# A change to a kernel

A Trainium2 kernel in Tile for eight cores. Each change is traced through the code before it is run; then its result is given, and at the end why.

## The inputs

From the reference program:

~~~python
D_MODEL = 1024
BATCH = 1
SEQ = 512
DEPTH = 1
HEAD_DIM = 64
D_MIX = D_MODEL
NSA_WIDTH = D_MIX // 2
NSA_HEADS = NSA_WIDTH // HEAD_DIM
NSA_KV_HEADS = 2
NSA_GQA = NSA_HEADS // NSA_KV_HEADS
KV_WIDTH = NSA_KV_HEADS * HEAD_DIM
CMP_BLOCK = 32
CMP_STRIDE = 16
CMP_HIDDEN = 2 * HEAD_DIM
SEL_BLOCK = 64
SEL_TOPK = 16
WINDOW = 512
Q_BLOCK = 64
N_BRANCH = 3
RWKV_WIDTH = D_MIX - NSA_WIDTH
RWKV_HEADS = RWKV_WIDTH // HEAD_DIM
DECAY_LORA = 64
AAA_LORA = 64
GATE_LORA = 128
D_FF = 4 * D_MODEL
RMS_EPS = 1e-6
GN_EPS = HEAD_DIM * 1e-5
NEG_BIG = -1e30
FORCED_SCORE = 1e6
NSA_SIZES = (NSA_WIDTH,) + (KV_WIDTH,) * 6 + (NSA_HEADS * N_BRANCH,)
RWKV_SIZES = (RWKV_WIDTH,) * 3 + (DECAY_LORA, AAA_LORA, GATE_LORA)
NSA_COLS = sum(NSA_SIZES)
RWKV_COLS = sum(RWKV_SIZES)
D_IN_PROJ = NSA_COLS + RWKV_COLS
kernel_name = 'hybrid_nsa_rwkv7_layer'
_first_inputs = setup_float32
_narrow_inputs = setup_float32
~~~

The reference program's inputs, by name, type and shape, before any split over the cores:

~~~text
x: bfloat16 [1, 512, 1024]
ln_mix_g: bfloat16 [1, 1024]
w_in: bfloat16 [1, 1024, 3096]
nsa_gate_b: bfloat16 [1, 24]
q_norm_g: bfloat16 [1, 64]
kc_norm_g: bfloat16 [1, 64]
ks_norm_g: bfloat16 [1, 64]
kw_norm_g: bfloat16 [1, 64]
cmp_k_pos: bfloat16 [1, 32, 64]
cmp_k_w1: bfloat16 [1, 2048, 128]
cmp_k_w2: bfloat16 [1, 128, 64]
cmp_v_pos: bfloat16 [1, 32, 64]
cmp_v_w1: bfloat16 [1, 2048, 128]
cmp_v_w2: bfloat16 [1, 128, 64]
rwkv_mu: bfloat16 [1, 1792]
rwkv_w0: bfloat16 [1, 512]
rwkv_w2: bfloat16 [1, 64, 512]
rwkv_a0: bfloat16 [1, 512]
rwkv_a2: bfloat16 [1, 64, 512]
rwkv_g2: bfloat16 [1, 128, 512]
rwkv_k_k: bfloat16 [1, 512]
rwkv_k_a: bfloat16 [1, 512]
rwkv_r_k: bfloat16 [1, 8, 64]
rwkv_lnx_w: bfloat16 [1, 512]
rwkv_lnx_b: bfloat16 [1, 512]
w_out: bfloat16 [1, 1024, 1024]
ln_ffn_g: bfloat16 [1, 1024]
w_ff1: bfloat16 [1, 1024, 4096]
w_ff2: bfloat16 [1, 4096, 1024]
~~~

## The kernel

This version passes the check below. Parts that the changes do not touch are left out, as marked.

~~~python
import numpy as np
import ml_dtypes
import concourse.bass as bass
from concourse import mybir
F32 = mybir.dt.float32
BF = mybir.dt.bfloat16
AF = mybir.ActivationFunctionType
OP = mybir.AluOpType
AX = mybir.AxisListType
T = 512
D = 1024
C1 = -0.5 * float(np.exp(-0.5))
NEG = -1.0e30
EIGHT = ("core_a", "core_b", "hbm")
def input_shard_spec():
    return {
        "nsa_gate_b": (None, EIGHT),
        "rwkv_w0": (None, EIGHT),
        "rwkv_a0": (None, EIGHT),
        "rwkv_w2": (None, None, EIGHT),
        "rwkv_a2": (None, None, EIGHT),
        "rwkv_g2": (None, None, EIGHT),
# ... lines 23 to 59 left out
def kernel(tc, ins, outs):
# ... lines 61 to 75 left out
    ):
        def bank(tag, bufs, dt=F32, p=128, f=512):
            return ps.tile([p, f], dt, name=tag, tag=tag, bufs=bufs)
        def mm(**kw):
            return bank("mm", 4, **kw)
        def cb(**kw):
            return bank("cb", 4, **kw)
        cst = keep.tile([128, 1152], BF, name="cst")
        tab = keep.tile([128, 640], F32, name="tab")
        valid = keep.tile([128, 4, 32], BF, name="valid")
# ... lines 86 to 93 left out
        wo = keep.tile([128, 8, 1024], BF, name="wo")
        f1 = keep.tile([128, 8, 2048], BF, name="f1")
        f2 = keep.tile([128, 16, 1024], BF, name="f2")
        xres = keep.tile([128, 1024], BF, name="xres")
        mine = keep.tile([128, 2, 4, 128], BF, name="mine")
        va = keep.tile([128, 8], F32, name="va")
        vec = keep.tile([128, 46], F32, name="vec")
        eps = keep.tile([128, 4], F32, name="eps")
        zer = keep.tile([128, 128], BF, name="zer")
        nc.gpsimd.memset(zer[:], 0.0)
        onesb = keep.tile([128, 4], BF, name="onesb")
        nc.gpsimd.memset(onesb[:], 1.0)
        onesf = keep.tile([128, 64], F32, name="onesf")
# ... lines 107 to 113 left out
        warm = sb.tile([128, 512], BF, name="warm", tag="sqy")
        nc.gpsimd.memset(warm[:], 0.5)
        xt_ = [pr.tile([128, 1024], BF, name="x", tag="x", bufs=4) for _ in range(4)]
        xd = ins["x"][0].rearrange("(t p) d -> p t d", p=128)
        gbc = pr.tile([128, 1024], BF, name="gbc")
        wi = ins["w_in"][0].rearrange("(k p) c -> p k c", p=128)
        w_lo = pr.tile([128, 8, 128], BF, name="w_lo")
        w_xg = pr.tile([128, 8, 128], BF, name="w_xg")
        w_kq = pr.tile([128, 8, 2, 64], BF, name="w_kq")
        w_vr = pr.tile([128, 8, 2, 64], BF, name="w_vr")
        w_ks = sb.tile([128, 8, 2, 64], BF, name="w_ks")
        w_kv = sb.tile([128, 8, 2, 64], BF, name="w_kv")
        w_tm = sb.tile([128, 8, 131], BF, name="w_tm")
        R0 = 1304
        ra = pr.tile([8, 128], BF, name="ra")
        rb_ = sb.tile([46, 128], BF, name="rb")
# ... lines 130 to 152 left out
        w2d = sb.tile([128, 2, 64], BF, name="w2d")
        nc.gpsimd.dma_start(out=w2d[0:64, 0, :], in_=ins["rwkv_w2"][0])
        nc.gpsimd.dma_start(out=w2d[64:128, 0, :], in_=ins["rwkv_a2"][0])
        g2 = sb.tile([128, 64], BF, name="g2")
# ... lines 157 to 162 left out
        cw1 = sb.tile([128, 2, 16, 128], BF, name="cw1")
        cw2 = sb.tile([128, 2, 64], BF, name="cw2")
# ... lines 165 to 169 left out
        gb = sb.tile([128, 3], BF, name="gb")
# ... lines 171 to 180 left out
        ss = sb.tile([128, 4], F32, name="ss")
        rsd = sb.tile([128, 4], F32, name="rsd")
        xT = sb.tile([128, 8, 512], BF, name="xT")
        junk = pr.tile([128, 1024], BF, name="junk", bufs=1)
        ENG = mybir.EngineType
        b13 = []
        def proj_tiles2(p, parts, toks):
            for o, ws in parts:
                for t in toks:
                    i = t % 2
                    for k in range(8):
                        for p0, w in ws:
                            m = w.shape[-1]
                            nc.tensor.matmul(p[p0 : p0 + m, o + i * 128 : o + i * 128 + 128], lhsT=w[:, k, :], rhs=xT[:, k, t * 128 : t * 128 + 128], start=(k == 0), stop=(k == 7))
        def proj13(hf, toks):
            proj_tiles2(b13[hf], ((0, [(0, w_lo)]), (256, [(0, w_kq[:].rearrange("p k a c -> p k (a c)"))])), toks)
# ... lines 197 to 226 left out
        omu = keep.tile([128, 4], F32, name="omu")
        nc.vector.tensor_scalar(out=omu[:], in0=va[:, 0:4], scalar1=-1.0, scalar2=1.0, op0=OP.mult, op1=OP.add)
        gs = keep.tile([128, 4], F32, name="gs")
# ... lines 230 to 232 left out
        hb = keep.tile([128, 2], F32, name="hb")
# ... lines 234 to 238 left out
        def rdma(**kw):
            i1 = nc.gpsimd.dma_start(**kw)
            tc.add_manual_dep(i1.ins, last_pow.ins.name, nosync(), reason="after the norms")
# ... lines 242 to 251 left out
        for nm, pool in (("z3", pr), ("z4", pr), ("z1", sb), ("z2", sb)):
            zs[nm] = pool.tile([128, 512], F32, name=nm)
        bnd = pr.tile([128, 4], F32, name="bnd")
        def shift_mix(p, n0, n, rows, j, nm, prev=None):
            z = zs[nm][rows]
            nc.scalar.activation(z[:, n0 : n0 + n], p, AF.Identity, scale=omu[rows, j : j + 1])
            nc.vector.scalar_tensor_tensor(out=z[:, n0 + 1 : n0 + n], in0=p[:, 0 : n - 1], scalar=va[rows, j : j + 1], in1=z[:, n0 + 1 : n0 + n], op0=OP.mult, op1=OP.add)
            if prev is not None:
                nc.vector.scalar_tensor_tensor(out=z[:, n0 : n0 + 1], in0=prev, scalar=va[rows, j : j + 1], in1=z[:, n0 : n0 + 1], op0=OP.mult, op1=OP.add)
            return z[:, n0 : n0 + n]
        f32t = lambda nm, p=128, pool=pr: pool.tile([p, 512], F32, name=nm)
        lo = pr.tile([128, 512], BF, name="lo")
        thw, tha, e2, ea = (f32t(n) for n in ("thw", "tha", "e2", "ea"))
        gf, tg_ = tha, zs["z4"]
        sg = sb.tile([128, 512], BF, name="sg")
        ones = pr.tile([128, 256], F32, name="ones")
        nc.gpsimd.memset(ones[:], 1.0)
        Ls = pr.tile([128, 513], F32, name="Ls")
        nc.gpsimd.memset(Ls[:, 0:1], 0.0)
        wst = sb.tile([64, 4], F32, name="wst")
        sqk = pr.tile([128, 512], BF, name="sqk")
        ssk = pr.tile([128, 4], F32, name="ssk")
        rsk = pr.tile([128, 4], F32, name="rsk")
        bk = sb.tile([128, 4, 128], BF, name="bk")
        ar = sb.tile([128, 4, 2, 128], BF, name="ar")
        vb = pr.tile([128, 512], BF, name="vb")
        vt = sb.tile([128, 4, 64], BF, name="vt")
        bkt = sb.tile([128, 4, 128], BF, name="bkt")
        tanhs = []
        c4 = lambda ap: ap.rearrange("p (c t) -> p c t", t=128)
        def window(ap, n):
            return bass.AP(tensor=ap.tensor, offset=ap.offset, ap=[list(ap.ap[0]), [128, 2], [1, n]])
        d1 = pr.tile([128, 4, 129], F32, name="d1")
        qf = sb.tile([128, 512], F32, name="qf")
# ... lines 286 to 304 left out
        def head_a2(hf):
            s = 256 * hf
            cs = slice(2 * hf, 2 * hf + 2)
            psk = cb()
            for i in range(2):
                nc.tensor.matmul(psk[:, i : i + 1], lhsT=sqk[0:64, s + i * 128 : s + i * 128 + 128], rhs=pairones[0:64, 0:1], start=True, stop=True)
            nc.vector.tensor_scalar(out=ssk[:, cs], in0=psk[:, 0:2], scalar1=1e-24, scalar2=None, op0=OP.max)
            nc.gpsimd.tensor_tensor(out=rsk[:, cs], in0=ssk[:, cs], in1=eps[:, 2:4], op=OP.pow)
        prks = {}
        def head_b1(hf):
            s = 256 * hf
            hs = slice(s, s + 256)
            cs = slice(2 * hf, 2 * hf + 2)
            z1 = zs["z1"][:, hs]
            dg = pr.tile([128, 2, 128], F32, name="dg", bufs=2)
            nc.vector.tensor_tensor(out=dg[:], in0=ident.unsqueeze(1).broadcast_to([128, 2, 128]), in1=rsk[:, cs].unsqueeze(2).broadcast_to([128, 2, 128]), op=OP.mult)
            prk = cb()
            nc.tensor.matmul(prk[0:64, 0:256], lhsT=onesf[:], rhs=dg[:].rearrange("p a t -> p (a t)"), start=True, stop=True)
            prks[hf] = prk
        def head_b2(hf):
# ... lines 325 to 329 left out
            nc.vector.tensor_tensor_scan(out=Ls[:, 1 + s : 257 + s], data0=thw[:, hs], data1=ones[:], initial=Ls[:, s : s + 1] if hf else 0.0, op0=OP.add, op1=OP.add)
            mid = c4(Ls[:, 1 + s : 257 + s])[:, :, 63:64]
            nc.vector.tensor_tensor(out=d1[:, cs, :], in0=window(Ls[:, s : s + 257], 129), in1=mid.broadcast_to([128, 2, 129]), op=OP.subtract)
            nc.scalar.activation(e2[:, hs], d1[:, cs, 1:129], AF.Exp, scale=-C1)
# ... lines 334 to 337 left out
            nc.vector.scalar_tensor_tensor(out=z1[0:64], in0=z1[0:64], scalar=va[0:64, 4:5], in1=prk[0:64, 0:256], op0=OP.mult, op1=OP.mult)
            nc.vector.tensor_tensor(out=bk[:, cs], in0=c4(z1), in1=c4(gf[:, hs]), op=OP.mult)
            nc.vector.scalar_tensor_tensor(out=ar[0:64, cs, 0, :], in0=c4(z1[0:64]), scalar=-1.0, in1=c4(ea[0:64, hs]), op0=OP.mult, op1=OP.mult)
            nc.vector.tensor_copy(ar[64:128, cs, 0, :], ar[0:64, cs, 0, :])
        def r_part(hf):
            s = 256 * hf
            hs = slice(s, s + 256)
            cs = slice(2 * hf, 2 * hf + 2)
            z2 = zs["z2"][:, hs]
            nc.vector.tensor_tensor(out=ar[64:128, cs, 1, :], in0=c4(z2[64:128]), in1=c4(ea[64:128, hs]), op=OP.mult)
            nc.scalar.copy(ar[0:64, cs, 1, :], ar[64:128, cs, 1, :])
        i64 = ident[0:64, 0:64]
        v2 = lambda ap: ap.rearrange("p (c a) -> p c a", c=2)
        def evac(dst, src, eng):
            if eng == 0:
                nc.vector.tensor_copy(dst, src)
            else:
                nc.scalar.copy(dst, src)
# ... lines 356 to 358 left out
        def tl(name, *shape):
            tag = {"ee20": "q40", "ee21": "q41", "ee40": "q80", "ee41": "q81", "ee0": "q20", "ee1": "q21", "xa10": "s10", "xa11": "s11", "xa20": "s20", "xa21": "s21", "xa30": "s30", "xa31": "s31"}.get(name, name)
            return md.tile([128, *shape], BF, name=name, tag=tag)
        sqn = {"q2": 0, "q4": 1, "q8": 0, "ee2": 0, "ee4": 1}
        def squares(h, src, name, want=(0, 1)):
            dst = tl(name + str(h.i), 2, 2, 128)
            p = cb()
            for i in range(2):
                for a in want:
                    nc.tensor.matmul(p[:, i * 256 + a * 128 : i * 256 + a * 128 + 128], lhsT=src(i, 1 - a), rhs=src(i, a), start=True, stop=True)
            pv_ = p[:].rearrange("p (c a t) -> p c a t", c=2, a=2)
            if len(want) == 2:
                evac(dst[:], pv_, (sqn[name] + h.i + 1) % 2)
            else:
                evac(dst[:, :, want[0], :], pv_[:, :, want[0], :], (sqn[name] + h.i + 1) % 2)
            return dst
        def apply(h, lhs, rhs, name, add=True):
            dst = tl(name + str(h.i), 2, 128)
            p = cb()
            for i in range(2):
                o = p[:, i * 128 : i * 128 + 128]
                nc.tensor.matmul(o, lhsT=lhs(i), rhs=rhs[:, i], start=True, stop=True)
            pv_ = p[:, 0:256].rearrange("p (c t) -> p c t", c=2)
            if add:
                nc.vector.tensor_tensor(out=dst[:], in0=pv_, in1=rhs[:], op=OP.add)
            else:
                nc.vector.tensor_copy(dst[:], pv_)
            return dst
        def s_pre(h):
            pt = cb()
            for i in range(2):
                c = 2 * h.i + i
                nc.tensor.matmul(pt[:, 128 + i * 128 : 256 + i * 128], lhsT=bk[:, c, :], rhs=ident, start=True, stop=True)
                nc.tensor.matmul(pt[:, i * 64 : i * 64 + 64], lhsT=vb[0:64, c * 128 : c * 128 + 128], rhs=center[0:64, 0:64], start=True, stop=True)
            cs = slice(2 * h.i, 2 * h.i + 2)
            nc.scalar.copy(vt[:, cs], v2(pt[:, 0:128]))
            nc.scalar.copy(bkt[:, cs], v2(pt[:, 128:384]))
        def s_mats(h):
            h.dd, h.oo, h.ak, h.rk, h.rb = (tl(n + str(h.i), 2, k * 128) for n, k in (("dd", 2), ("oo", 1), ("ak", 1), ("rk", 1), ("rb", 1)))
            pA = cb()
            for i in range(2):
                c = 2 * h.i + i
                nc.tensor.matmul(pA[:, i * 128 : i * 128 + 128], lhsT=bk[0:64, c], rhs=ar[0:64, c, 0], start=True, stop=True)
                nc.tensor.matmul(pA[:, 256 + i * 128 : 384 + i * 128], lhsT=ar[0:64, c, 0], rhs=bk[0:64, c], start=True, stop=True)
            nc.vector.tensor_tensor(out=h.dd[:].rearrange("p a (c t) -> p a c t", c=2), in0=pA[:].rearrange("p (a c t) -> p a c t", a=2, c=2), in1=m_dd.rearrange("p (a t) -> p a t", a=2).unsqueeze(2).broadcast_to([128, 2, 2, 128]), op=OP.mult)
            nc.scalar.copy(h.oo[:], v2(pA[:, 256:512]))
            nc.gpsimd.tensor_tensor(out=h.oo[:], in0=h.oo[:], in1=m_off.unsqueeze(1).broadcast_to([128, 2, 128]), op=OP.mult)
        def s_mats2(h):
# ... lines 407 to 411 left out
            raw = md.tile([128, 3, 2, 128], BF, name="raw", bufs=2)
# ... lines 413 to 418 left out
        def s_q2(h):
            h.q2 = squares(h, lambda i, a: h.dd[:, 1 - a, i * 128 : i * 128 + 128], "q2")
            h.s1 = tl("s1" + str(h.i), 2, 128)
            nc.gpsimd.tensor_tensor(out=h.s1[:], in0=v2(h.dd[:, 0]), in1=ident.unsqueeze(1).broadcast_to([128, 2, 128]), op=OP.add)
        def s_xr(h):
            h.xr = tl("xr" + str(h.i), 2, 128)
            p = cb()
            for i in range(2):
                c = 2 * h.i + i
                nc.tensor.matmul(p[:, i * 128 : i * 128 + 64], lhsT=ar[0:64, c, 0], rhs=i64, start=True, stop=True)
                nc.tensor.matmul(p[:, i * 128 + 64 : i * 128 + 128], lhsT=h.ak[:, i], rhs=vt[:, c], start=True, stop=True)
            nc.scalar.copy(h.xr[:], v2(p[:, 0:256]))
        def s_q4(h):
            h.q4 = squares(h, lambda i, a: h.q2[:, i, a], "q4")
            h.s2 = apply(h, lambda i: h.q2[:, i, 0], h.s1, "s2")
        def s_q8(h):
            h.q8 = squares(h, lambda i, a: h.q4[:, i, a], "q8", want=(0,))
            h.s3 = apply(h, lambda i: h.q4[:, i, 0], h.s2, "s3")
        def s_s4(h):
            h.s4 = apply(h, lambda i: h.q8[:, i, 0], h.s3, "s4")
        def s_ee(h):
            h.ee = tl("ee" + str(h.i), 2, 2, 128)
            p = cb()
            for i in range(2):
                nc.tensor.matmul(p[:, i * 256 : i * 256 + 128], lhsT=h.s4[:, i], rhs=h.oo[:, i], start=True, stop=True)
                nc.tensor.matmul(p[:, i * 256 + 128 : i * 256 + 256], lhsT=h.oo[:, i], rhs=h.s4[:, i], start=True, stop=True)
            evac(h.ee[:], p[:].rearrange("p (c a t) -> p c a t", c=2, a=2), h.i)
            h.x1 = apply(h, lambda i: h.s4[:, i], h.xr, "xa1", add=False)
        def s_ee2(h):
            h.ee2 = squares(h, lambda i, a: h.ee[:, i, a], "ee2")
            h.x2 = apply(h, lambda i: h.ee[:, i, 1], h.x1, "xa2")
        def s_ee4(h):
            h.ee4 = squares(h, lambda i, a: h.ee2[:, i, a], "ee4", want=(1,))
            h.x3 = apply(h, lambda i: h.ee2[:, i, 1], h.x2, "xa3")
        def s_xf(h):
            h.xf = apply(h, lambda i: h.ee4[:, i, 1], h.x3, "xa4")
        qt = md.tile([64, 4, 128], BF, name="qt")
        hw = md.tile([64, 3, 64], F32, name="hw")
        gt = md.tile([64, 2, 64], BF, name="gt")
        ms = md.tile([64, 4, 64], BF, name="ms")
        def s_state(h):
            cset = (0, 1) if h.i == 0 else (2,)
            pG = cb()
            for n_, c in enumerate(cset):
                i = c - 2 * h.i
                o = pG[0:64, n_ * 64 : n_ * 64 + 64]
                nc.tensor.matmul(o, lhsT=bkt[:, c, 0:64], rhs=h.xf[:, i, 64:128], start=True, stop=False)
                nc.tensor.matmul(o, lhsT=bkt[:, c, 64:128], rhs=vt[:, c], start=False, stop=True)
                if c > 0:
                    o = pG[0:64, 128:192]
                    nc.tensor.matmul(o, lhsT=h.xf[:, i, 0:64], rhs=bkt[:, c, 0:64], start=True, stop=False)
                    nc.tensor.matmul(o, lhsT=i64, rhs=i64, start=False, stop=True)
            nc.scalar.copy(gt[:, h.i], pG[0:64, 128:192])
            n = len(cset)
            c0 = cset[0]
            nc.vector.tensor_tensor(out=hw[:, c0 : c0 + n], in0=pG[0:64, 0 : n * 64].rearrange("p (c v) -> p c v", c=n), in1=wst[:, c0 : c0 + n].unsqueeze(2).broadcast_to([64, n, 64]), op=OP.mult)
            if h.i == 0:
                nc.vector.tensor_copy(ms[:, 1], hw[:, 0])
            pQ = cb()
            for i in range(2):
                c = 2 * h.i + i
                o = pQ[0:64, i * 128 : i * 128 + 128]
                nc.tensor.matmul(o, lhsT=h.xf[:, i, 0:64], rhs=h.rb[:, i], start=True, stop=False)
                nc.tensor.matmul(o, lhsT=i64, rhs=ar[0:64, c, 1], start=False, stop=True)
            nc.scalar.copy(qt[:, 2 * h.i : 2 * h.i + 2], v2(pQ[0:64, 0:256]))
        def s_state2(h):
            c = 1 + h.i
            pm = cb()
            nc.tensor.matmul(pm[0:64, 0:64], lhsT=gt[:, c - 1], rhs=ms[:, c], start=True, stop=True)
            nc.vector.scalar_tensor_tensor(out=ms[:, c + 1], in0=pm[0:64, 0:64], scalar=wst[:, c : c + 1], in1=hw[:, c], op0=OP.mult, op1=OP.add)
        gg = md.tile([64, 512], F32, name="gg", tag="w_ks")
        gw = md.tile([64, 512], F32, name="gw", tag="gbc")
        rk = md.tile([128, 512], BF, name="rk", tag="vb")
        bv = md.tile([64, 512], F32, name="bv", tag="e2")
        sqy = md.tile([128, 512], BF, name="sqy", tag="sqy")
        rsy = md.tile([64, 512], F32, name="rsy", tag="junk")
        z2 = zs["z2"]
        def s_gate():
            pg = cb()
            nc.tensor.matmul(pg[0:64, :], lhsT=g2[:], rhs=sg[:], start=True, stop=True)
            nc.scalar.copy(gg[:], pg[0:64, :])
            nc.scalar.activation(gw[:], pg[0:64, :], AF.Identity, scale=vec[0:64, 0:1])
            nc.gpsimd.tensor_tensor(out=c4(rk[64:128]), in0=ar[64:128, :, 1, :], in1=bk[64:128], op=OP.mult)
            pb = cb()
            nc.tensor.matmul(pb[0:64, :], lhsT=rkm[64:128], rhs=rk[64:128], start=True, stop=True)
            nc.vector.tensor_tensor(out=bv[:], in0=pb[0:64, :], in1=z2[0:64], op=OP.mult)
            nc.vector.scalar_tensor_tensor(out=bv[:], in0=bv[:], scalar=vec[0:64, 1:2], in1=gg[:], op0=OP.add, op1=OP.mult)
        def s_out(h):
            hs = slice(256 * h.i, 256 * h.i + 256)
            cs = slice(2 * h.i, 2 * h.i + 2)
            pY = cb()
            for i in range(2):
                c = 2 * h.i + i
                o = pY[0:64, i * 128 : i * 128 + 128]
                nc.tensor.matmul(o, lhsT=vt[:, c], rhs=h.rk[:, i], start=True, stop=False)
                nc.tensor.matmul(o, lhsT=h.xf[:, i, 64:128], rhs=h.rb[:, i], start=False, stop=(c == 0))
                if c > 0:
                    nc.tensor.matmul(o, lhsT=ms[:, c], rhs=qt[:, c], start=False, stop=True)
            nc.scalar.activation(sqy[0:64, hs], pY[0:64, 0:256], AF.Square)
            nc.vector.tensor_tensor(out=gw[:, hs], in0=pY[0:64, 0:256], in1=gw[:, hs], op=OP.mult)
        def s_out2(h):
            hs = slice(256 * h.i, 256 * h.i + 256)
            cs = slice(2 * h.i, 2 * h.i + 2)
            pvr = cb()
            nc.tensor.matmul(pvr[0:64, 0:256], lhsT=pairmean[0:64, 0:64], rhs=sqy[0:64, hs], start=True, stop=True)
            rsqrt_into(rsy[:, hs], pvr[0:64, 0:256], eps[0:64, 1:2])
            nc.vector.tensor_tensor(out=rsy[:, hs], in0=rsy[:, hs], in1=gw[:, hs], op=OP.mult)
            nc.vector.tensor_tensor(out=mine[64:128, 0, cs, :], in0=c4(rsy[:, hs]), in1=c4(bv[:, hs]), op=OP.add)
            nc.vector.tensor_copy(mine[64:128, 1, cs, :], mine[64:128, 0, cs, :])
        hv[0].i, hv[1].i = 0, 1
        h0, h1 = hv
        wv = lambda w: w[:].rearrange("p k a c -> p k (a c)")
        fillers = []
        def fill(n):
            for _ in range(n):
                if fillers:
                    fillers.pop(0)()
        def drain_to(mark):
            while mark not in done and fillers:
                fillers.pop(0)()
        done = set()
        late = {}
        def rsqrt_into(dst, src, bias, scale=1.0):
            i1 = nc.scalar.activation(dst, src, AF.Ln, scale=scale, bias=bias)
            tc.add_manual_dep(i1.ins, pre.ins.name, nosync(), reason="table order")
            nc.scalar.activation(dst, dst, AF.Exp, scale=-0.5)
        def add_project(w, after, mark):
            box = []
            def step(k):
                if k == 0:
                    box.append(mm())
                p = box[0]
                nc.tensor.matmul(p[:], lhsT=w[:, k, :], rhs=xT[:, k, :], start=(k == 0), stop=(k == 7))
                if k == 7:
                    late[mark] = lambda: after(p)
                    done.add(mark)
            fillers.extend((lambda k=k: step(k)) for k in range(8))
        kf = sb.tile([128, 512], F32, name="kf", tag="z3")
        kcs = md.tile([128, 2, 8, 34], BF, name="kcs")
        vsw = sb.tile([128, 4, 128], BF, name="vsw")
        gl = sb.tile([128, 4, 3], F32, name="gl")
        def after_ks(p):
            nc.scalar.copy(kf[:], p[:])
        def after_vr(p):
            shift_mix(p[:], 0, 512, slice(0, 128), 1, "z2")
            nc.gpsimd.tensor_copy(vb[0:64, :], zs["z2"][0:64])
        def after_kv(p):
            for j in range(2):
                src = p[64 * j : 64 * j + 64].rearrange("p (n a u) -> p u a n", a=8, u=2)
                nc.scalar.copy(kcs[0:64, j, :, 1:33], src[:, 0])
                nc.vector.tensor_copy(kcs[64:128, j, :, 1:33], src[:, 1])
        def after_xg(p):
            shift_mix(p[:], 0, 512, slice(0, 128), 3, "z4")
            z4 = zs["z4"]
            nc.vector.tensor_scalar(out=z4[:], in0=z4[:], scalar1=-1.0, scalar2=80.0, op0=OP.mult, op1=OP.min)
        def gate_act():
            z4 = zs["z4"]
            i1 = nc.scalar.activation(z4[:], z4[:], AF.Exp)
            tc.add_manual_dep(i1.ins, last_exp[-1].ins.name, nosync(), reason="keep the softmax first")
            nc.scalar.activation(z4[:], z4[:], AF.Ln, bias=1.0)
            nc.scalar.activation(sg[:], z4[:], AF.Exp, scale=-1.0)
# ... lines 580 to 600 left out
        def norm_sq(p, rows, name):
            sq = sb.tile([128, 512], BF, name=name + "_sq", tag={"qn": "lo", "kn": "kn_sq"}[name])
            nc.gpsimd.tensor_tensor(out=sq[rows], in0=p[rows], in1=p[rows], op=OP.mult)
            nrm[name] = sq
        def head_norm(p, rows, gvec, name):
            sq = nrm[name]
            pm_ = mm()
            nc.tensor.matmul(pm_[rows], lhsT=pairmean[rows, rows], rhs=sq[rows], start=True, stop=True)
            rs = sb.tile([128, 512], F32, name=name + "_rs", tag={"qn": "w_kq", "kn": "w_lo"}[name])
            rsqrt_into(rs[rows], pm_[rows], eps[rows, 0:1])
            o = sb.tile([128, 512], BF, name=name)
            nc.vector.scalar_tensor_tensor(out=o[rows], in0=p[rows], scalar=gvec[rows], in1=rs[rows], op0=OP.mult, op1=OP.mult)
            return o
        U = [(3, 0), (3, 1), (2, 0), (2, 1), (1, 0), (1, 1), (0, 0), (0, 1)]
        hy = md.tile([128, 2, 31], F32, name="hy")
        hh = md.tile([128, 2, 31], BF, name="hh")
        vcm = md.tile([32, 64], BF, name="vcm")
        sqc = md.tile([64, 31], BF, name="sqc")
        rsc = md.tile([64, 31], F32, name="rsc")
        kcn = md.tile([64, 32], BF, name="kcn")
        hx = md.tile([128, 2, 31], F32, name="hx")
        hb2 = md.tile([128, 2], F32, name="hb2")
        cbx = {}
        def add_compress():
            def step(j, a0):
                if j == 0 and a0 == 0:
                    cbx["ph"] = mm()
                    nc.tensor.matmul(cbx["ph"][:, 0:66], lhsT=zer[:], rhs=cst[:, 0:66], start=True, stop=False)
                ph = cbx["ph"]
                for a in range(a0, a0 + 4):
                    u = 0 if a < 8 else 1
                    nc.tensor.matmul(ph[:, j * 33 + u : j * 33 + u + 32], lhsT=cw1[:, j, a, :], rhs=kcs[:, j, a % 8, 2 * u : 2 * u + 32], start=False, stop=(j == 1 and a == 15))
            fillers.extend((lambda j=j, a=a: step(j, a)) for j in range(2) for a in range(0, 16, 4))
            fillers.append(lambda: done.add("cmp"))
        def compress_gelu():
            ph = cbx["ph"]
            phv = ph[:, 0:66].rearrange("p (j n) -> p j n", j=2)
            nc.scalar.copy(hb2[:], phv[:, :, 0])
            nc.vector.tensor_tensor(out=hb2[:], in0=phv[:, :, 32], in1=hb2[:], op=OP.add)
            nc.vector.tensor_tensor(out=hx[:], in0=phv[:, :, 1:32], in1=hb2[:].unsqueeze(2).broadcast_to([128, 2, 31]), op=OP.add)
            gelu_c = 2.0 * float(np.sqrt(2.0 / np.pi))
            nc.gpsimd.tensor_tensor(out=hy[:], in0=hx[:], in1=hx[:], op=OP.mult)
            nc.gpsimd.tensor_scalar(out=hy[:], in0=hy[:], scalar1=0.044715, scalar2=1.0, op0=OP.mult, op1=OP.add)
            nc.gpsimd.tensor_tensor(out=hy[:], in0=hy[:], in1=hx[:], op=OP.mult)
            nc.gpsimd.tensor_scalar(out=hy[:], in0=hy[:], scalar1=-60.0 / gelu_c, scalar2=None, op0=OP.max)
        def compress_gelu2():
            gelu_c = 2.0 * float(np.sqrt(2.0 / np.pi))
            i1 = nc.scalar.activation(hy[:], hy[:], AF.Exp, scale=-gelu_c)
            tc.add_manual_dep(i1.ins, last_exp[-1].ins.name, nosync(), reason="keep the softmax first")
            nc.vector.tensor_scalar(out=hy[:], in0=hy[:], scalar1=1.0, scalar2=None, op0=OP.add)
            nc.vector.reciprocal(hy[:], hy[:])
            nc.vector.tensor_tensor(out=hh[:], in0=hx[:], in1=hy[:], op=OP.mult)
        def compress_b():
            ph = cbx["ph"]
            pk, pk2 = ph[:, 128:256], ph[:, 256:320]
            nc.tensor.matmul(pk[0:64, 0:31], lhsT=cw2[:, 0], rhs=hh[:, 0], start=True, stop=True)
            nc.tensor.matmul(pk[0:31, 64:128], lhsT=hh[:, 1], rhs=cw2[:, 1], start=True, stop=True)
            nc.scalar.copy(vcm[0:31], pk[0:31, 64:128])
            nc.scalar.activation(sqc[:], pk[0:64, 0:31], AF.Square)
        def compress_c():
            ph = cbx["ph"]
            pk, pk2 = ph[:, 128:256], ph[:, 256:320]
            nc.tensor.matmul(pk2[0:64, 0:31], lhsT=pairmean[0:64, 0:64], rhs=sqc[:], start=True, stop=True)
            rsqrt_into(rsc[:], pk2[0:64, 0:31], eps[0:64, 0:1])
            nc.gpsimd.memset(kcn[:], 0.0)
            nc.vector.scalar_tensor_tensor(out=kcn[:, 0:31], in0=pk[0:64, 0:31], scalar=vec[0:64, 5:6], in1=rsc[:], op0=OP.mult, op1=OP.mult)
        den = md.tile([128, 4, 3], F32, name="den")
        wg = md.tile([128, 4, 3], F32, name="wg")
        pOs = []
        def get_pO():
            if not pOs:
                pOs.append(mm())
                nc.tensor.matmul(pOs[0][:], lhsT=zer[:], rhs=cst[:, 0:512], start=True, stop=False)
            return pOs[0]
        def busy(n, stop=False):
            nc.tensor.matmul(get_pO()[64:128, 0:n], lhsT=zer[:, 0:64], rhs=cst[:, 0:n], start=False, stop=stop)
        pes = {}
        last_exp = []
        def unit_a(t, b):
            n = 128 * (t + 1)
            h0 = b * 64
            pS = mm()
            nc.tensor.matmul(pS[:, 0:n], lhsT=qn[h0 : h0 + 64, t * 128 : t * 128 + 128], rhs=kn[h0 : h0 + 64, 0:n], start=True, stop=True)
            sS = md.tile([128, 512], F32, name="sS", tag="x", bufs=4)
            nm = md.tile([128, 1], F32, name="nm", bufs=4)
            nc.vector.tensor_tensor_reduce(out=sS[:, 0:n], in0=pS[:, 0:n], in1=tab[:, 512 - n : 512], scale=-1.0, scalar=3.0e38, op0=OP.add, op1=OP.min, accum_out=nm[:])
            pe = md.tile([128, 512], BF, name="pe", bufs=4)
            wc = wg[:, t, b + 1 : b + 2]
            i1 = nc.scalar.activation(pe[:, 0:n], sS[:, 0:n], AF.Exp, scale=-1.0, bias=nm[:], accum_out=den[:, t, b + 1 : b + 2])
            last_exp.append(i1)
            nc.vector.tensor_tensor(out=wc, in0=den[:, t, b + 1 : b + 2], in1=gl[:, t, b + 1 : b + 2], op=OP.mult)
            nc.vector.reciprocal(wc, wc)
            nc.vector.tensor_scalar(out=pe[:, 0:n], in0=pe[:, 0:n], scalar1=wc, scalar2=None, op0=OP.mult)
            pes[(t, b)] = pe
        def unit_b(t, b):
            pe = pes[(t, b)]
            n = 128 * (t + 1)
            h0 = b * 64
            pT = cb(dt=BF, f=1024)
            for j in range(t + 1):
                nc.tensor.transpose(pT[:, j * 128 : j * 128 + 128], pe[:, j * 128 : j * 128 + 128], ident)
            pTs = md.tile([128, 512], BF, name="pTs", bufs=3)
            evac(pTs[:, 0:n], pT[:, 0:n], 1 - b)
            pes[(t, b)] = pTs
        def unit_c(t, b):
            h0 = b * 64
            pTs = pes[(t, b)]
            pO = get_pO()
            for j in range(t + 1):
                nc.tensor.matmul(pO[0:64, t * 128 : t * 128 + 128], lhsT=vsw[:, j, h0 : h0 + 64], rhs=pTs[:, j * 128 : j * 128 + 128], start=False, stop=((t, b) == U[-1]))
        def cmp_attn():
            psc = cb()
            for t in range(4):
                nc.tensor.matmul(psc[:, t * 32 : t * 32 + 32], lhsT=qn[0:64, t * 128 : t * 128 + 128], rhs=kcn[:], start=True, stop=True)
            sc = md.tile([128, 4, 32], F32, name="sc")
            mx = md.tile([128, 4], F32, name="mx")
            for t in range(4):
                nc.vector.tensor_tensor_reduce(out=sc[:, t, :], in0=psc[:, t * 32 : t * 32 + 32], in1=tab[:, 512 + t * 32 : 544 + t * 32], scale=-1.0, scalar=3.0e38, op0=OP.add, op1=OP.min, accum_out=mx[:, t : t + 1])
            for t in range(4):
                nc.scalar.activation(sc[:, t, 0:31], sc[:, t, 0:31], AF.Exp, scale=-1.0, bias=mx[:, t : t + 1], accum_out=den[:, t, 0:1])
            nc.vector.tensor_tensor(out=wg[:, :, 0], in0=den[:, :, 0], in1=gl[:, :, 0], op=OP.mult)
            nc.vector.reciprocal(wg[:, :, 0], wg[:, :, 0])
            nc.vector.tensor_tensor(out=sc[:, :, 0:31], in0=sc[:, :, 0:31], in1=valid[:, :, 0:31], op=OP.mult)
            pc = md.tile([128, 4, 32], BF, name="pc")
            nc.vector.tensor_tensor(out=pc[:, :, 0:31], in0=sc[:, :, 0:31], in1=wg[:, :, 0:1].broadcast_to([128, 4, 31]), op=OP.mult)
            cbx["pc"] = pc
        def cmp_attn2():
            pc = cbx["pc"]
            pct = cb(dt=BF, f=1024)
            for t in range(4):
                nc.tensor.transpose(pct[0:31, t * 128 : t * 128 + 128], pc[:, t, 0:31], ident)
            pcs = md.tile([128, 512], BF, name="pcs", tag="sqk")
            nc.scalar.copy(pcs[0:31], pct[0:31, 0:512])
            cbx["pcs"] = pcs
        def cmp_attn3():
            pcs = cbx["pcs"]
            pO = get_pO()
            for t in range(4):
                nc.tensor.matmul(pO[0:64, t * 128 : t * 128 + 128], lhsT=vcm[0:31], rhs=pcs[0:31, t * 128 : t * 128 + 128], start=False, stop=False)
        pipe = [("a", 0), ("a", 1), ("a", 2)]
        for u in range(8):
            pipe.append(("b", u))
            if u + 3 < 8:
                pipe.append(("a", u + 3))
            pipe.append(("c", u))
        def att(n=1):
            for _ in range(n):
                if pipe:
                    k, u = pipe.pop(0)
                    {"a": unit_a, "b": unit_b, "c": unit_c}[k](*U[u])
        pe_region = tc.manual_schedule(engines={ENG.PE})
        pe_region.__enter__()
        upper, full = slice(64, 128), slice(0, 128)
        head_a(0)
        add_project(wv(w_ks), after_ks, "ks")
        add_project(wv(w_vr), after_vr, "vr")
        add_project(wv(w_kv), after_kv, "kv")
        add_values()
        fill(4)
        head_a2(0)
        fill(2)
        head_a(1)
        fill(3)
        head_b1(0)
        head_b2(0)
        fill(2)
        head_a2(1)
        pre = nc.scalar.preload_act_table_set("natural_log_exp_and_others")
        for ti in tanhs:
            tc.add_manual_dep(pre.ins, ti.ins.name, nosync(), reason="table order")
        fill(5)
        head_b1(1)
        head_b2(1)
        late["ks"]()
        for hf in range(2):
            nc.scalar.copy(qf[64:128, 256 * hf : 256 * hf + 256], b13[hf][64:128, 256:512])
        s_mats(h0)
        norm_sq(kf, full, "kn")
        norm_sq(qf, upper, "qn")
        late["vr"]()
        fill(4)
        s_q2(h0)
        fill(2)
        pv = mm(dt=BF, f=64)
        nc.tensor.transpose(pv[:, 0:46], rb_[:], ident[0:46, 0:46])
        nc.scalar.copy(vec[:], pv[:, 0:46])
        pv4 = vec[:, 14:46].rearrange("p (j u a) -> p u j a", j=2, u=2)
        nc.gpsimd.tensor_copy(kcs[:, :, :, 0], pv4[:, 0])
        nc.gpsimd.tensor_copy(kcs[:, :, :, 33], pv4[:, 1])
        gq = keep.tile([128, 1], F32, name="gq")
        nc.gpsimd.tensor_scalar(out=gq[:], in0=vec[:, 3:4], scalar1=0.125, scalar2=None, op0=OP.mult)
        rkm = keep.tile([128, 64], BF, name="rkm")
        nc.gpsimd.tensor_copy(rkm[:], vec[:, 2:3].broadcast_to([128, 64]))
        s_mats(h1)
        fill(2)
        kn = head_norm(kf, full, vec[:, 4:5], "kn")
        r_part(0)
        r_part(1)
        s_q4(h0)
        fill(2)
        drain_to("kv")
        late["kv"]()
        s_q2(h1)
        qn = head_norm(qf, upper, gq[:, 0:1], "qn")
        nc.gpsimd.tensor_copy(qn[0:64], qn[64:128])
        fill(2)
        s_pre(h0)
        s_q8(h0)
        fill(3)
        s_q4(h1)
        fill(3)
        s_mats2(h0)
        drain_to('vals')
        att()
        add_compress()
        add_project(w_xg[:], after_xg, "xg")
        s_s4(h0)
        fill(4)
        s_q8(h1)
        att()
        s_pre(h1)
        drain_to("cmp")
        compress_gelu()
        s_xr(h0)
        s_mats2(h1)
        s_ee(h0)
        fill(2)
        att()
        s_s4(h1)
        s_xr(h1)
        fill(2)
        compress_gelu2()
        att()
        s_ee2(h0)
        fill(2)
        att()
        drain_to("xg")
        s_ee(h1)
        late["xg"]()
        att(2)
        s_ee4(h0)
        att(2)
        gate_act()
        s_ee2(h1)
        compress_b()
        att(2)
        s_xf(h0)
        compress_c()
        att(2)
        for c in range(3):
            a, b = Ls[0:64, c * 128 + 64 : c * 128 + 65], Ls[0:64, c * 128 + 192 : c * 128 + 193]
            nc.vector.tensor_tensor(out=wst[:, c : c + 1], in0=b, in1=a, op=OP.subtract)
        nc.scalar.activation(wst[:, 0:3], wst[:, 0:3], AF.Exp, scale=C1)
        s_ee4(h1)
        att()
        s_state(h0)
        cmp_attn()
        att()
        s_xf(h1)
        s_state2(h0)
        att()
        s_gate()
        s_state(h1)
        att()
        cmp_attn2()
        att(2)
        s_out(h0)
        s_state2(h1)
        att(2)
        s_out(h1)
        cmp_attn3()
        s_out2(h0)
        att(2)
        s_out2(h1)
        att(22)
        busy(512, True)
        pO = pOs[0]
        nc.scalar.copy(mine[0:64, 0], c4(pO[0:64, :]))
        nc.vector.tensor_copy(mine[0:64, 1], c4(pO[0:64, :]))
        front_cm.__exit__(None, None, None)
        with tc.sbuf_pool(name="late", bufs=1, reuse_waits="tile") as lt:
            yr = lt.tile([128, 8, 128], BF, name="yr")
            with tc.collective(replica_groups=G8, shared_outs=[yr[:]], sems=1) as cc:
                (recv,) = cc.sems
                n = cc.remote_dma_broadcast_einops(yr[:], mine[:].rearrange("p a b t -> p (a b) t"), remote_sem=recv, rearrange="R p S f -> S p R f")
                cc.wait_inc(recv, n, acquire=[yr[:]])
            x1t = lt.tile([128, 8, 128], BF, name="x1t")
            x1b = lt.tile([128, 8, 128], BF, name="x1b")
            sqx = lt.tile([128, 8, 128], BF, name="sqx")
            x1h = lt.tile([128, 1024], F32, name="x1h")
            sx = lt.tile([128, 4], F32, name="sx")
            hid = lt.tile([128, 16, 128], BF, name="hid")
            pws = tc.manual_schedule(engines={ENG.DVE})
            pws.__enter__()
            px = [mm(), mm()]
            for h in range(2):
                for m in range(4):
                    ms_ = slice((4 * h + m) * 128, (4 * h + m) * 128 + 128)
                    nc.tensor.matmul(px[h][:, m * 128 : m * 128 + 128], lhsT=xres[:, ms_], rhs=ident, start=(m == 0), stop=False)
            pwm = cb()
            for _ in range(7):
                nc.tensor.matmul(pwm[:], lhsT=cst[:, 0:128], rhs=cst[:, 0:512], start=True, stop=True)
            for h in range(2):
                p = px[h]
                for m in range(4):
                    ms_ = slice((4 * h + m) * 128, (4 * h + m) * 128 + 128)
                    for r in range(8):
                        nc.tensor.matmul(p[:, m * 128 : m * 128 + 128], lhsT=wo[:, r, ms_], rhs=yr[:, r, :], start=False, stop=(r == 7 and m == 3))
                m4 = slice(4 * h, 4 * h + 4)
                nc.vector.tensor_tensor(out=x1t[:, m4], in0=c4(p[:]), in1=vec[:, 6 + 4 * h : 10 + 4 * h].unsqueeze(2).broadcast_to([128, 4, 128]), op=OP.mult)
                nc.scalar.copy(x1b[:, m4], c4(p[:]))
                nc.scalar.activation(sqx[:, m4], c4(p[:]), AF.Square)
            def ff1_mm(p, m4, m, k, start, stop):
                c0 = (m4 * 4 + m) * 128
                nc.tensor.matmul(p[:, m * 128 : m * 128 + 128], lhsT=f1[:, k, c0 : c0 + 128], rhs=x1t[:, k, :], start=start, stop=stop)
            def ff1_act(p, m4):
                rl = lt.tile([128, 512], F32, name="rl", bufs=2)
                nc.scalar.activation(rl[:], p[:], AF.Relu)
                nc.vector.tensor_tensor(out=hid[:, m4 * 4 : m4 * 4 + 4, :], in0=c4(rl[:]), in1=c4(p[:]), op=OP.mult)
            pf = [mm(), mm()]
            for k0 in (0, 4):
                for m4 in range(2):
                    for k in range(k0, k0 + 4):
                        for m in range(4):
                            ff1_mm(pf[m4], m4, m, k, k == 0 and m == 0, k == 7 and m == 3)
                    if k0 == 4:
                        ff1_act(pf[m4], m4)
            pt = cb(dt=BF, f=1024)
            for k in range(8):
                nc.tensor.transpose(pt[:, k * 128 : k * 128 + 128], x1b[:, k, :], ident)
            nc.scalar.mul(x1h[:], pt[:], 0.5)
            pss = cb()
            for k in range(8):
                nc.tensor.matmul(pss[:, 0:1], lhsT=sqx[:, k, :], rhs=onesb[:, 0:1], start=(k == 0), stop=(k == 7))
            nc.vector.tensor_scalar(out=sx[:, 1:2], in0=pss[:, 0:1], scalar1=1.0 / D, scalar2=1e-6, op0=OP.mult, op1=OP.add)
            nc.vector.reciprocal(sx[:, 2:3], sx[:, 1:2])
            for m4 in range(2, 4):
                p = mm()
                for m in range(4):
                    for k in range(8):
                        ff1_mm(p, m4, m, k, k == 0, k == 7)
                ff1_act(p, m4)
            cols = [0, 384, 640, 896, 1024]
            NP = len(cols) - 1
            outv = out[0].rearrange("(g p) d -> p g d", p=128)
            pend = []
            def finish_piece(h, every):
                W = cols[h + 1] - cols[h]
                fin = lt.tile([128, 4, W], BF, name=f"fin{h}")
                ev = every[:].rearrange("p (a g) f -> p g a f", a=2)
                nc.vector.tensor_tensor(out=fin[:], in0=ev[:, :, 0, :], in1=ev[:, :, 1, :], op=OP.add)
                nc.sync.dma_start(out=outv[:, :, cols[h] : cols[h + 1]], in_=fin[:])
            parts, everys = [], []
            for h in range(NP):
                W = cols[h + 1] - cols[h]
                parts.append(lt.tile([128, W], BF, name=f"part{h}"))
                everys.append(lt.tile([128, 8, W], BF, name=f"every{h}"))
            with tc.collective(replica_groups=G8, shared_outs=[t[:] for t in everys], sems=NP) as cc:
                for h in range(NP):
                    p = mm()
                    hs = slice(cols[h], cols[h + 1])
                    W = cols[h + 1] - cols[h]
                    part, every = parts[h], everys[h]
                    for k in range(16):
                        nc.tensor.matmul(p[:, 0:W], lhsT=hid[:, k, :], rhs=f2[:, k, hs], start=(k == 0), stop=(k == 15))
                    if h == 2:
                        pend.pop(0)()
                    nc.vector.scalar_tensor_tensor(out=part[:], in0=p[:, 0:W], scalar=sx[:, 2:3], in1=x1h[:, hs], op0=OP.mult, op1=OP.add)
                    n = cc.remote_dma_broadcast_einops(every[:], part[:], remote_sem=cc.sems[h], repeat="R p f -> S p R f")
                    cc.wait_inc(cc.sems[h], n, acquire=[every[:]])
                    pend.append(lambda h=h, every=every: finish_piece(h, every))
                for f in pend:
                    f()
            pws.__exit__(None, None, None)
            pe_region.__exit__(None, None, None)
~~~

## The check

Each version is built for the chip and then run in the instruction-level simulator with its race detector on. The run must end, and the outputs must be finite and agree with the reference within bounds. A version can fail by a data race, a semaphore race, a deadlock, NaN or inf, wrong values, a read of memory that it has not written, or a refusal by the build. The simulator fills memory that was never written with NaN and refuses most reads of bytes that still belong to an earlier tile. Tile gives a tile its slot at its first write; tiles of one tag take their slots in the order in which the code first writes them, while other ready work may be reordered; a deadlock over slots is found when the kernel is built.

## Change 1, to the kernel above

~~~diff
--- before.py
+++ after.py
@@ -859,24 +859,24 @@
         s_xf(h1)
         s_state2(h0)
         att()
+        s_state(h1)
+        cmp_attn2()
+        att()
         s_gate()
-        s_state(h1)
-        att()
-        cmp_attn2()
-        att(2)
         s_out(h0)
         s_state2(h1)
+        att()
+        s_out(h1)
         att(2)
-        s_out(h1)
+        s_out2(h0)
         cmp_attn3()
-        s_out2(h0)
-        att(2)
+        att()
         s_out2(h1)
         att(22)
         busy(512, True)
         pO = pOs[0]
         nc.scalar.copy(mine[0:64, 0], c4(pO[0:64, :]))
-        nc.vector.tensor_copy(mine[0:64, 1], c4(pO[0:64, :]))
+        nc.vector.tensor_copy(mine[0:64, 1], mine[0:64, 0])
         front_cm.__exit__(None, None, None)
         with tc.sbuf_pool(name="late", bufs=1, reuse_waits="tile") as lt:
             yr = lt.tile([128, 8, 128], BF, name="yr")
~~~

### Trace

1. The hunk moves calls and rewrites one copy.
 - `s_gate()` (cb tiles `pg`, `pb`; tiles `gg`, `gw`, `rk`, `bv` on tags w_ks, gbc, vb, e2) moves after `s_state(h1)`, `cmp_attn2()` and an `att()`.
 - `cmp_attn2()` (cb `pct`, tile `pcs` on tag sqk) moves directly behind `s_state(h1)`.
 - `s_out(h1)` gets one `att()` before it and two after it.
 - `s_out2(h0)` now comes before `cmp_attn3()`, and one `att()` stands before `s_out2(h1)`.
 - `mine[0:64, 1]` is copied from `mine[0:64, 0]` instead of `pO`.

2. Does `s_state(h1)` need anything from `s_gate`? It reads `bkt`, `vt`, `h.xf`, `h.rb`, `ar[0:64, c, 1]`, `wst` and `i64`. It writes `gt[:, 1]`, `hw[:, 2]` and `qt[:, 2:4]`. `s_gate` writes `gw`, `gg`, `rk` and `bv` only. The plain `rk` is not `h.rk`, which is its own `tl` tile. The sets do not meet.

3. Are the values made by `s_gate` still written before their reads? `s_out(h0)` reads `gw` in `out=gw[:, hs], in0=pY[0:64, 0:256], in1=gw[:, hs]`; `s_out2` reads `bv`. The new order is `s_gate`, `s_out(h0)`, `s_state2(h1)`, so the activation that writes `gw` is still traced first. `sg` comes from `gate_act()`, far above.

4. State chain: `s_state2(h0)` writes `ms[:, 2]` from `gt[:, 0]`, `ms[:, 1]` and `hw[:, 1]`. `s_state2(h1)` writes `ms[:, 3]` from `gt[:, 1]`, `ms[:, 2]` and `hw[:, 2]`, after `s_state(h1)`. `s_out(h1)` reads `ms[:, 2]`, `ms[:, 3]` and `qt[:, 2:4]`, after both. `s_out(h0)` needs `ms[:, 1]` and `qt[:, 1]` from `s_state(h0)`. Each producer precedes its reader.

5. Count of the pipe: 3 a, then 8 b, 5 a and 8 c, 24 entries. The calls up to the one behind `s_state2(h0)` take 1+1+1+1+1+2+2+2+2+1+1+1 = 16, the sixteenth being b of unit 4. Before the change: 17 (a7), 18-19 (c4, b5), 20-21 (c5, b6), 22-23 (c6, b7), 24 (c7). After it: 17 a7; 18 c4; 19-20 b5, c5; 21 b6; then `att(22)` pops c6, b7, c7. All 24 still run.

6. Could `cmp_attn3` fall after the matmul with `stop=((t, b) == U[-1])`? It runs after entry 20 and c7 is entry 24, so it stays inside the group. `pO` was opened by the `zer` matmul with `start=True` over all 512 columns; later writes use `start=False`. By the Trainium skill, such matmuls add where the bit is set, so the order among them does not alter the sum beyond rounding. `vcm` and `pcs` are written in `compress_b` and `cmp_attn2`, both earlier.

7. Can the cb ring of 4 lock up under the fixed PE order? New first writes after `psc`: `s_xf(h1)`, `pm`, pT4, pG, pQ, `pct`, `pg`, `pb`, pY0, `pm`, pY1, pT5, `pvr`, pT6, `pvr`, pT7. A lock needs a reader that depends on a later PE instruction. pY0's readers need `gw`, which needs `pg`, two tiles earlier. `pb`'s reader needs `z2` only; the next op adds `gg`, from `pg`. `pct`'s reader writes `pcs` on tag sqk, whose earlier tile was last read in `head_a2`. pT5's reader needs one of three `pTs` slots: units 2, 3 and 4 hold them before it, and c2 is entry 12. pT6 needs c3 (entry 15), pT7 needs c4 (entry 18). Every reader depends backward.

8. The mm ring: a7 writes one `pS`; `pO` is held throughout. `ph` has its last reader in `compress_c`, earlier, and every other `pS` frees on its reduce. `pe` has 4 buffers: a7 needs unit 3's, last read by b3 at entry 13.

9. Reused tags vb, e2, gbc, w_ks, sqy and junk: is an old tile still needed? `vb` is last read in `s_pre(h1)`, the `w_ks` weights in `add_project`, and `warm` is at the start. `head_b2` is partly left out, but it is called earlier. `s_gate` only moves later, and these first writes keep their order within each tag.

10. The copy: `nc.scalar.copy(mine[0:64, 0], c4(pO[0:64, :]))` writes bf16 [64, 4, 128]; the vector copy reads those bytes and writes slot 1 at the same partitions. Is the ACT-to-DVE read ordered? Both are accesses of the tracked tile `mine`, so a semaphore is generated. One SBUF input, bf16 to bf16, no PSUM: legal, and the value equals the former rounding of `pO`. The ACT and DVE reads of one bank are gone. The broadcast reads `mine[:]` after all four writes.

11. Forecast: no fault is found. The riskiest new access is the read of `mine[0:64, 0]`, closed by the preceding `nc.scalar.copy` into that slice; the riskiest order is the cb ring, closed by step 7. The version is expected to pass.

Verdict before the run: it passes the check (chance of passing: 92 in 100).

### Result

The version passed the check.

## Why change 1 passed

A near version read memory that it had not written, or went out of bounds:

~~~text
concourse.bass_interp.WorkerFailure: Worker process crashed during simulation: 1 (exit code 1), 2 (exit code 1), 3 (exit code 1), 4 (exit code 1), 5 (exit code 1), 6 (exit code 1), 7 (exit code 1), 8 (exit code 1)
Worker 1 raised RuntimeError: Attempt to read data for sbuf tensor gw_396 (id: 76) accessed memory that's potentially conflicting with
- gbc_131 (line 118, id: 25)
(The other workers' errors are in this exception's `raised`, and on stderr.)
~~~

From that version to this one:

~~~diff
--- before.py
+++ after.py
@@ -863,7 +863,7 @@
         cmp_attn2()
         att()
+        s_gate()
         s_out(h0)
         s_state2(h1)
-        s_gate()
         att()
         s_out(h1)
@@ -877,5 +877,5 @@
         pO = pOs[0]
         nc.scalar.copy(mine[0:64, 0], c4(pO[0:64, :]))
-        nc.vector.tensor_copy(mine[0:64, 1], c4(pO[0:64, :]))
+        nc.vector.tensor_copy(mine[0:64, 1], mine[0:64, 0])
         front_cm.__exit__(None, None, None)
         with tc.sbuf_pool(name="late", bufs=1, reuse_waits="tile") as lt:
~~~

The easiest place to break is `gw`, which `gw = md.tile([64, 512], F32, name="gw", tag="gbc")` puts in the bytes that `gbc` held. The code gives it one initialising write, in `s_gate`: `nc.scalar.activation(gw[:], pg[0:64, :], AF.Identity, scale=vec[0:64, 0:1])`. `s_out` then updates it in place: `nc.vector.tensor_tensor(out=gw[:, hs], in0=pY[0:64, 0:256], in1=gw[:, hs], op=OP.mult)`. The version moves `s_gate()` past `s_state(h1)`, `cmp_attn2()` and `att()`, but keeps it in front of `s_out(h0)`.

The near version had `s_gate()` after `s_out(h0)` and `s_state2(h1)`. The product for `h0` then read `gw` before its activation was written in program order, so those bytes were still counted to `gbc`. The message names that pair, `gw_396` against `gbc_131`; in the printed code this product in `s_out(h0)` is the only read of `gw` that comes before `s_gate()` there.

The rule, from the stated behaviour of Tile and the simulator, is that a tile gets its slot at its first write and most reads of bytes that still belong to an earlier tile are refused. The other differing line copies `mine[0:64, 0]` after `nc.scalar.copy` has written it, and has no part in the message.

On a chip. No chip run of this version is shown, and a pass in the simulator leaves that open.

The trace in hindsight. The forecast was right. Step 3 decided it: `gw` is written in `s_gate` before `s_out(h0)` reads it. It argued only from values; the tag and its old owner came in step 9, which gives no last read of `gbc`, since those lines are left out, and rests on the order within the tag.

Step 10, "after all four writes": six instructions write `mine`, two in each of the two `s_out2` calls and the two copies after `busy`. The conclusion holds, since all six are traced before the broadcast. Step 7 says that the readers of `pY0` need `gw`: only the vector product does, while the `AF.Square` activation writes `sqy` and does not; its conclusion stands.

The recount of step 5 agrees: 24 entries, 16 popped before the hunk's first new `att()`. The clean build settles the slot order of step 7, and the clean run settles, for the simulator, the reused tags of step 9.

To carry over. When a call that first writes a tile on a reused tag is moved, find every read and in-place update of that tile and check that the first write still stands before all of them in program order.
